# A change to a kernel

A Trainium2 kernel in raw Bass. Each change is traced through the code before it is run; then its result is given, and at the end why.

## The inputs

From the reference program:

~~~python
D_MODEL = 1024
BATCH = 1
SEQ = 512
DEPTH = 2
PLE_DIM = 256
HEAD_DIM = 64
N_Q_HEADS = 16
N_KV_HEADS = 4
Q_PER_KV = N_Q_HEADS // N_KV_HEADS
WINDOW = 128
BLOCK = 128
ROPE_THETA = 10000.0
ATT_Q = N_Q_HEADS * HEAD_DIM
ATT_KV = N_KV_HEADS * HEAD_DIM
RW_HEADS = 16
RW_HEAD = 64
RW_DIM = RW_HEADS * RW_HEAD
DECAY_RANK = 64
ICLR_RANK = 64
GATE_RANK = 160
RW_SHIFT_COLS = 3 * RW_DIM + DECAY_RANK + ICLR_RANK + GATE_RANK
D_IN = ATT_Q + 2 * ATT_KV + RW_SHIFT_COLS + 2 * D_MODEL
FFN_DIM = 2816
CONV_W = 3
NORM_EPS = 1e-6
GN_EPS = 64e-5
GRID_W = 64
CTX_LEN = 256
N_MIXERS = 3
Q_BLOCK = 128
ROPE_BASE = 10000.0
DIFF_DH = 64
DIFF_HEADS = D_MODEL // (2 * DIFF_DH)
GQA_DH = 128
GQA_HEADS = D_MODEL // GQA_DH
GQA_KV_HEADS = max(GQA_HEADS // 4, 1)
GQA_GROUP = GQA_HEADS // GQA_KV_HEADS
GLA_HEADS = 4
GLA_DK = D_MODEL // 2
GLA_DV = D_MODEL
GLA_DK_H = GLA_DK // GLA_HEADS
GLA_DV_H = GLA_DV // GLA_HEADS
GLA_GATE_RANK = 16
GLA_TAU = 16.0
GLA_CHUNK = 64
def setup_inputs(seed=0):
    out = dict(first_inputs(seed))
    for name, value in second_inputs(seed + 1).items():
        if name != "x":
            out[name + "_2"] = value
    return out
def setup_inputs(seed=0):
    import zlib
    import numpy as np
    out = dict(_drawn_inputs(seed))
    spreads = {}
    factors = {'att_sinks': 4.557,
     'rw_gn_b': 5.147,
     'conv_b': 4.876,
     'ctx_2': 3.694,
     'ada_b_2': 8.0,
     'norm1_g_2': 8.0,
     'norm2_g_2': 8.0,
     'diff_q_norm_2': 8.0,
     'diff_k_norm_2': 8.0,
     'diff_lambda_q1_2': 64.0,
     'diff_lambda_k1_2': 64.0,
     'diff_lambda_q2_2': 8.0,
     'diff_lambda_k2_2': 8.0,
     'diff_subln_2': 8.0,
     'gqa_q_norm_2': 8.0,
     'gqa_k_norm_2': 8.0}
    for name, (base, spread) in spreads.items():
        noise = np.random.default_rng([zlib.crc32(name.encode()), seed]).standard_normal(out[name].shape)
        drawn = base * np.exp(spread * noise) if base else spread * noise
        out[name] = jnp.asarray(drawn.astype(out[name].dtype))
    for name, factor in factors.items():
        out[name] = (out[name] * factor).astype(out[name].dtype)
    return out
~~~

## The kernel

This version passes the check below. Parts that the changes do not touch are left out, as marked.

~~~python
import numpy as np
import concourse.bass as bass
import concourse.mybir as mybir
F32 = mybir.dt.float32
F32R = mybir.dt.float32r
I32 = mybir.dt.int32
ALU = mybir.AluOpType
ACT = mybir.ActivationFunctionType
AX_X = mybir.AxisListType.X
P = 128
D = 1024
DT = D // P
S = 512
CTX = 256
T2 = S + CTX
# ... lines 16 to 22 left out
EPS = 1e-6
# ... lines 24 to 27 left out
PIECE = 8
# ... lines 29 to 35 left out
SEG1 = [(0, S)]
# ... lines 37 to 50 left out
for _n, _w in (("ada_b", 96), ("norm1", 16), ("norm2", 16), ("dq", 1), ("dk", 1), ("gq", 1), ("gk", 1),
               ("subln", 1), ("lam", 4), ("cond", 16)):
    COLS2[_n] = _at
    _at += _w
NC2 = _at
CONST = {}
_at = 0
# ... lines 58 to 64 stand in the diff
class Order:
    def __init__(self, names, late):
        self.count, self.n = {}, 0
        for c in range(NCH + 1):
            for name in names.split():
                if (c > 0) if name in late.split() else (c < NCH):
# ... lines 71 to 80 left out
class Sem:
    def __init__(self, nc, name):
        self.h, self.n = nc.alloc_semaphore(name), 0
    def take(self, k):
        base = self.n
        self.n += k
        return base
def go(*programs):
    for p in programs:
        if p is not None:
            for _ in p:
# ... lines 92 to 96 left out
class Prog:
    def __init__(self, nc, a):
        self.nc, self.a = nc, a
        self.T, self.V, self.A, self.G = nc.tensor, nc.vector, nc.scalar, nc.gpsimd
        self.views = {}
        self.ring = nc.alloc_sbuf_tensor("ring", [P, TURN, P], F32)
        self.hi = [nc.alloc_sbuf_tensor(f"whi{i}", [P, PIECE * P], F32R) for i in range(2)]
        self.lo = [nc.alloc_sbuf_tensor(f"wlo{i}", [P, PIECE * P], F32R) for i in range(2)]
# ... lines 105 to 111 stand in the diff
        self.x_spill = nc.dram_tensor("x_spill", [P, DT, S], F32)
        self.m_spill = nc.dram_tensor("m_spill", [P, DT, S], F32)
        self.h_spill = nc.dram_tensor("h_spill", [P, DT, S], F32)
        sem = lambda name: Sem(nc, name)
        self.s_fence = sem("fence")
        self.s_full = [sem(f"w_full{i}") for i in range(SLOTS)]
        self.s_cut_hi, self.s_cut_lo, self.s_mm, self.s_raw = sem("cut_hi"), sem("cut_lo"), sem("mm"), sem("raw")
        self.s_load, self.s_par, self.s_ple_in = sem("load"), sem("load_par"), sem("load_ple")
        self.s_st_x, self.s_ld_x, self.s_st_m, self.s_ld_m = sem("st_x"), sem("ld_x"), sem("st_m"), sem("ld_m")
        self.s_st_h, self.s_ld_h, self.s_out = sem("st_h"), sem("ld_h"), sem("st_out")
        self.s_vq, self.s_gq = sem("dve_seq"), sem("pool_seq")
# ... lines 123 to 129 stand in the diff
            for _ in range(tiles // PIECE):
                p = len(self.kinds)
                self.kinds.append(kind)
                self.cut_of.append(len(self.piece_of) if kind == "cut" else None)
                if kind == "cut":
                    self.piece_of.append(p)
# ... lines 136 to 139 left out
    def view(self, name, at, *shape, dt=F32):
        n = int(np.prod(shape))
        assert at + n <= BIG, (name, at, shape)
        if name in self.views:
            assert self.views[name][1:] == (at, shape), name
        else:
            t = self.nc.alloc_sbuf_tensor_at(name, [P, *shape], dt, offset=self.big_at + 4 * at)
            self.views[name] = (t, at, shape)
        return self.views[name][0]
    def c(self, name, w=128):
        return self.con[:, CONST[name]:CONST[name] + w]
# ... lines 151 to 154 left out
    def vdone(self):
        self.V.wait_ge(self.s_vq.h, self.s_vq.n)
    def vq(self, i):
        i.then_inc(self.s_vq.h, 1)
        self.s_vq.n += 1
# ... lines 160 to 174 left out
    def plan(self, n_steps, width=1):
        base, steps = self.s_mm.take(n_steps), []
        for i in range(n_steps):
            p, at = divmod(self.tile, PIECE)
            k = self.cut_of[p]
            steps.append(Step(p, k, at, width, at == 0, base + i + 1))
            if at + width == PIECE:
                self.cut_end[k] = base + i + 1
# ... lines 183 to 185 left out
    def plan_raw(self, n_steps, width=1):
        base, steps = self.s_raw.take(n_steps), []
# ... lines 188 to 200 left out
    def act_cuts(self, last):
        while self.act_cut <= last:
# ... lines 203 to 209 left out
            self.A.copy(self.hi[k % 2][:], raw).then_inc(self.s_cut_hi.h, 1)
            self.act_cut += 1
    def dve_cuts(self, last):
        while self.dve_cut <= last:
# ... lines 214 to 217 left out
            self.V.tensor_tensor(self.lo[k % 2][:], raw, self.hi[k % 2][:].bitcast(F32),
                                 ALU.subtract).then_inc(self.s_cut_lo.h, 1)
            self.dve_cut += 1
    def halves_of(self, st):
        if st.first:
            self.T.wait_ge(self.s_cut_lo.h, st.cut + 1)
        return self.hi[st.cut % 2][:, st.cols], self.lo[st.cut % 2][:, st.cols]
# ... lines 225 to 238 left out
    def column(self, steps, xh, xl, segs, banks, ready=None):
        T, ps = self.T, self.ps
        kt = len(steps)
        for q, st in enumerate(steps):
            hi, lo = self.halves_of(st)
            if ready:
                ready(q)
            for (c0, cw), b in zip(segs, banks):
                T.matmul(ps[:, b, 0:cw], hi, xh(q, c0, cw), start=q == 0, stop=False, skip_group_check=True)
                T.matmul(ps[:, b, 0:cw], hi, xl(q, c0, cw), start=False, stop=False, skip_group_check=True)
            for (c0, cw), b in zip(segs, banks):
# ... lines 250 to 343 stand in the diff
            for j in range(n):
                if ready:
                    ready(j)
                self.A.copy(hi(j), raw(j)).then_inc(self.s_hhi.h, 1)
            yield
        def dve():
            for j in range(n):
                self.V.wait_ge(self.s_hhi.h, b_hi + j + 1)
                self.V.tensor_tensor(lo(j), raw(j), hi(j).bitcast(F32), ALU.subtract).then_inc(self.s_hlo.h, 1)
# ... lines 353 to 355 left out
    def dense(self, cols, xh, xl, segs, banks_of, free, ready=None, pe_tick=None, act_tick=None,
              dve_tick=None, pool_tick=None):
        first = cols[0][0].cut
        def pe():
            for n, steps in enumerate(cols):
                free(n)
                self.column(steps, xh, xl, segs, banks_of(n), ready if n == 0 else None)
# ... lines 363 to 365 left out
        def act():
            self.act_cuts(min(first + 1, self.ahead(first)))
            for n, steps in enumerate(cols):
# ... lines 369 to 374 left out
        def dve():
            self.dve_cuts(min(first + 1, self.ahead(first)))
            for n, steps in enumerate(cols):
# ... lines 378 to 383 left out
        def pool():
            for n, steps in enumerate(cols):
# ... lines 386 to 393 left out
        sem = lambda name: Sem(self.nc, name)
# ... lines 395 to 416 left out
    def hybrid(self, layer):
        nc, T, V, A, G, ps = self.nc, self.T, self.V, self.A, self.G, self.ps
# ... lines 419 to 426 left out
        A.dma_start(self.x_spill.ap(), self.X[:, :, 0:S]).then_inc(self.s_st_x.h, 16)
# ... lines 428 to 452 left out
    def query_key_value(self, hh, hl, h_hi, h_lo, b_lo):
        T, V, A, G, ps = self.T, self.V, self.A, self.G, self.ps
# ... lines 455 to 465 left out
        dst = lambda n: q_[:, n, :] if n < DT else kk[:, n - DT, :]
# ... lines 467 to 478 left out
        def act_tick(n, value):
# ... lines 480 to 483 left out
            A.copy(raw[n % 2][:], ps[:, n % 4, :]).then_inc(self.s_raw_c.h, 1)
        def turn(n):
# ... lines 486 to 489 left out
            V.tensor_tensor(dst(n), t1[n % 2][:], t2[n % 2][:], ALU.add).then_inc(self.s_roped.h, 1)
# ... lines 491 to 498 left out
        def ready(q):
            T.wait_ge(self.s_nlo.h, b_lo + q + 1)
        go(*self.dense(cols, hh, hl, SEG1, lambda n: [n % 4], free, ready, pe_tick, act_tick, dve_tick, pool_tick))
        def pe():
            rot(n_out - 1)
            T.wait_ge(self.s_raw_c.h, b_raw + n_out)
            for q, st in enumerate(rows):
                hi, lo = self.halves_of(st)
                for tt in range(4):
# ... lines 508 to 510 left out
                    m = T.matmul(ps[:, tt, 0:256], h_lo[:, q, toks], hi, start=False, stop=q == DT - 1,
                                 skip_group_check=True)
                m.then_inc(self.s_mm.h, 1)
            yield
        def act():
# ... lines 516 to 519 left out
            A.copy(vt[:], ps[:, 0:4, 0:256]).then_inc(self.s_vt.h, 1)
# ... lines 521 to 529 left out
    def window_attention(self):
        T, V, A, G, ps, sml = self.T, self.V, self.A, self.G, self.ps, self.sml
# ... lines 532 to 538 left out
        N = len(steps)
# ... lines 540 to 548 left out
        def pe_scores(it):
# ... lines 550 to 553 left out
            for hh in range(4):
# ... lines 555 to 557 left out
                m = T.matmul(o, q_[rows, h // 2, n * P:(n + 1) * P], kdup[rows, g, k0:k0 + kw], start=True, stop=True,
                             skip_group_check=True)
# ... lines 560 to 572 left out
        def pe_values(it):
            n, g = steps[it]
            i, kw, bank = it % 2, width(n), 6 + it % 2
# ... lines 576 to 597 left out
        def act():
# ... lines 599 to 602 left out
            for it in range(N + 1):
                if it < N:
                    n, g = steps[it]
                    i, lo = it % 2, 256 - width(n)
# ... lines 607 to 626 left out
        def dve():
            for it in range(N + 1):
                if it < N:
                    n, g = steps[it]
                    i, kw, lo = it % 2, width(n), 256 - width(n)
                    mx, nm, sm, es = (stat(i, q) for q in range(4))
                    band = self.con[:, CONST["band"] + lo:CONST["band"] + 256].unsqueeze(1).to_broadcast([P, 2, kw])
# ... lines 634 to 664 left out
        def pool():
            for it in range(N):
                n, g = steps[it]
                i, kw, lo = it % 2, width(n), 256 - width(n)
# ... lines 669 to 674 left out
    def gated(self, what, hh, hl, src, hi_at, lo_at, dst, extra=None):
        T, V, A, ps = self.T, self.V, self.A, self.ps
# ... lines 677 to 711 left out
        _, act, dve, _ = self.dense(cols, None, None, SEG1, None, None, act_tick=act_tick, dve_tick=dve_tick)
        go(pe(), act, dve)
    def shifted(self, hh, hl):
        T, V, A, G, ps = self.T, self.V, self.A, self.G, self.ps
# ... lines 716 to 719 left out
        N = 3 + 3 * DT
# ... lines 721 to 741 left out
        def dve_tick(n, value):
            V.wait_ge(self.s_dd.h, b_dd + n + 1)
            dst = low[:, n, :] if n < 3 else rkv[:, n - 3, :]
# ... lines 745 to 753 left out
        at = CONST["sel"] + 14 - 2 * tile
        return self.con[:, at:at + 2 * DT]
    def make_spread(self, spread):
        self.G.tensor_copy(spread, self.c("ident")[0:2 * DT, 0:2 * DT].unsqueeze(2).to_broadcast(
            [2 * DT, 2 * DT, 64])).then_inc(self.s_spr.h, 1)
        return self.s_spr.take(1) + 1
    def recurrence_inputs(self):
        T, V, A, G, ps, sml = self.T, self.V, self.A, self.G, self.ps, self.sml
# ... lines 762 to 781 left out
        def pe_head(j):
            T.wait_ge(self.s_ksq.h, b_ksq + j + 1)
            T.matmul(ps[0:2 * DT, 6, :], self.head_rows(j), f[j][:], start=j == 0, stop=j == DT - 1,
                     skip_group_check=True).then_inc(self.s_ksum.h, 1)
# ... lines 786 to 811 left out
        def act():
# ... lines 813 to 815 left out
            for j, st in enumerate(steps):
# ... lines 817 to 819 left out
                A.activation(BB[:, j, :], ps[:, b0 + 1, :], ACT.Sigmoid,
                             bias=self.p1("a0", j)).then_inc(self.s_ia.h, 1)
# ... lines 822 to 843 left out
                V.tensor_tensor_scan(f[8 + j][:], self.con[:, CONST["segs"]:CONST["segs"] + S], AT[:, j, :], 0.0,
                                     ALU.mult, ALU.add).then_inc(self.s_lc.h, 1)
# ... lines 846 to 888 left out
    def recurrence(self):
# ... lines 890 to 901 left out
        base = [(pe[g], act[g], dve[g], pool[g]) for g in range(2)]
# ... lines 903 to 908 left out
        for _ in range(LAG):
            next(first)
            yield
        for _ in second:
            next(first, None)
            yield
    def scan_pe(self, g, m, ops, base):
        T, ps = self.T, self.ps
        ident = self.c("ident")
# ... lines 918 to 923 left out
        def product(bank, at, wide, *terms):
            for j in range(GP):
                for u in range(2):
                    rows = slice(64 * u, 64 * u + 64)
                    for n, (lt, rh) in enumerate(terms):
                        i = T.matmul(ps[rows, 4 * g + bank, at + j * wide:at + (j + 1) * wide], lt(rows, GP * g + j),
                                     rh(rows, GP * g + j), start=n == 0, stop=n == len(terms) - 1,
                                     skip_group_check=True)
# ... lines 932 to 941 left out
        X, Pw, Y = mat("zz", 0), mat("zz", 1), mat("zz", 2)
# ... lines 943 to 1023 left out
    def scan_act(self, g, m, ops, base):
        A, ps = self.A, self.ps
# ... lines 1026 to 1029 left out
        def one(bank):
# ... lines 1031 to 1033 left out
        for c in range(NCH + 1):
# ... lines 1035 to 1040 left out
            if new:
                pe(c, "tx")
                A.copy(m["zz"][:, mine, 0, :], one(2)).then_inc(sa, 1)
            yield
            if new:
                pe(c, "x2")
                A.wait_ge(self.s_sg2[g].h, base[3] + SCAN_POOL.after(c, "pw"))
                A.copy(m["zz"][:, mine, 0:3:2, :], two(0)).then_inc(sa, 1)
            yield
            if new:
                pe(c, "p2")
                A.copy(m["zz"][:, mine, 0:3:2, :], two(1)).then_inc(sa, 1)
            yield
            if new:
                pe(c, "p3")
                A.copy(m["zz"][:, mine, 2, :], one(0)).then_inc(sa, 1)
            if old:
                pe(c, "yy")
                A.copy(ops[:, mine, (c - 1) * CH:c * CH], one(1)).then_inc(sa, 1)
            yield
            yield
            if new:
                pe(c, "h")
                A.copy(m["hh"][:, mine, :, :], two(3)).then_inc(sa, 1)
            yield
            if new:
                pe(c, "h2")
                A.copy(m["h2"][:, mine, :], one(0)).then_inc(sa, 1)
            yield
            if new:
                pe(c, "tb")
                A.copy(m["bkt"][:, mine, :, :], two(0)).then_inc(sa, 1)
                pe(c, "tv")
                A.copy(m["vt"][:, mine, :], one(2)).then_inc(sa, 1)
    def scan_dve(self, g, m, base):
        V, ps = self.V, self.ps
# ... lines 1077 to 1079 left out
        def pe(c, name):
            V.wait_ge(self.s_sp[g].h, base[0] + SCAN_PE.after(c, name))
        def one(bank):
# ... lines 1083 to 1089 left out
        for c in range(NCH + 1):
# ... lines 1091 to 1099 left out
            if old:
                pe(c, "u")
                V.tensor_copy(m["u"][:, mine, :], one(3)).then_inc(sv, 1)
            yield
            if new:
                pe(c, "p2")
                V.wait_ge(self.s_sg2[g].h, base[3] + SCAN_POOL.after(c, "pw"))
                V.tensor_tensor(Pw, one(2), Pw, ALU.add).then_inc(sv, 1)
            yield
            if new:
                pe(c, "p3")
                V.tensor_tensor(Pw, one(3), Pw, ALU.add).then_inc(sv, 1)
            yield
            if new:
                pe(c, "p4")
                V.tensor_tensor(Pw, one(2), Pw, ALU.add).then_inc(sv, 1)
            if old:
                pe(c, "st")
                V.tensor_tensor(m["st"][:, mine, :], one(0), m["st"][:, mine, :], ALU.add).then_inc(sv, 1)
                V.wait_ge(sv, base[2] + SCAN_DVE.after(c, "st"))
# ... lines 1120 to 1124 left out
            if new:
                pe(c, "q")
                V.tensor_copy(Pw, one(1)).then_inc(sv, 1)
            yield
            if new:
                pe(c, "w1")
                V.tensor_tensor(Pw, one(2), Pw, ALU.add).then_inc(sv, 1)
# ... lines 1132 to 1134 left out
            if new:
                pe(c, "w2")
                V.wait_ge(sv, base[2] + SCAN_DVE.after(c, "w1"))
                V.tensor_tensor(m["pf"][:, mine, :], one(1), Pw, ALU.add).then_inc(sv, 1)
    def scan_pool(self, g, m, base):
        G = self.G
        mine = slice(GP * g, GP * g + GP)
        eye = self.c("eye64", CH).unsqueeze(1).to_broadcast([P, GP, CH])
        for c in range(NCH + 1):
            yield
            yield
            if c < NCH:
                G.wait_ge(self.s_sa[g].h, base[1] + SCAN_ACT.after(c, "tx"))
                G.tensor_tensor(m["zz"][:, mine, 1, :], m["zz"][:, mine, 0, :], eye,
                                ALU.add).then_inc(self.s_sg2[g].h, 1)
            for _ in range(7):
                yield
    def recurrence_out(self):
        T, V, A, G, ps = self.T, self.V, self.A, self.G, self.ps
        (Y, _, _), BON = self.r_k_v(), self.X
# ... lines 1155 to 1162 left out
        b_mean, b_sub, b_sq, b_sum = (s.take(DT) for s in (self.s_ymean, self.s_ysub, self.s_ysq, self.s_ysum))
# ... lines 1164 to 1166 left out
        def pe_head(j):
            T.wait_ge(self.s_ysq.h, b_sq + j + 1)
            T.matmul(ps[0:2 * DT, 6, :], self.head_rows(j), f[j][:], start=j == 0, stop=j == DT - 1,
                     skip_group_check=True).then_inc(self.s_ysum.h, 1)
        def pe():
# ... lines 1172 to 1179 left out
            for j in range(DT):
                if j >= 2:
                    T.wait_ge(self.s_ygate.h, b_gate + j - 1)
                T.matmul(ps[:, 2 + j % 2, :], self.raw_of(steps[2 * j]), low[:, 1, :], start=True, stop=False,
                         skip_group_check=True).then_inc(self.s_raw.h, 1)
                T.matmul(ps[:, 2 + j % 2, :], self.raw_of(steps[2 * j + 1])[0:32, :], low[0:32, 2, :], start=False,
                         stop=True, skip_group_check=True).then_inc(self.s_raw.h, 1)
# ... lines 1187 to 1194 left out
        def act():
            for j in range(DT):
                A.wait_ge(self.s_ysub.h, b_sub + j + 1)
                A.activation(f[j][:], Y[:, j, :], ACT.Square).then_inc(self.s_ysq.h, 1)
            A.wait_ge(self.s_rv1.h, b_rv1 + 1)
            A.activation(rv, rv, ACT.Sqrt).then_inc(self.s_rv2.h, 1)
# ... lines 1201 to 1205 left out
        def dve():
            for j in range(DT):
                V.wait_ge(self.s_ymean.h, b_mean + j + 1)
                V.tensor_tensor(Y[:, j, :], Y[:, j, :], ps[:, j % 2, :], ALU.subtract).then_inc(self.s_ysub.h, 1)
            V.wait_ge(self.s_ysum.h, b_sum + DT)
            V.tensor_scalar(rv, ps[0:2 * DT, 6, :], 1.0 / HD, GN_EPS, ALU.mult, ALU.add).then_inc(self.s_rv1.h, 1)
            V.wait_ge(self.s_rv2.h, b_rv2 + 1)
            V.reciprocal(rv, rv).then_inc(self.s_rv.h, 1)
            for j in range(DT):
# ... lines 1215 to 1217 left out
                V.tensor_scalar(Y[:, j, :], Y[:, j, :], self.p1("gn_w", j), self.p1("gn_b", j), ALU.mult,
                                ALU.add).then_inc(self.s_yaff.h, 1)
# ... lines 1220 to 1223 left out
        def pool():
            for j in range(DT):
                G.wait_ge(self.s_yaff.h, b_aff + j + 1)
                G.tensor_tensor(Y[:, j, :], Y[:, j, :], BON[:, j, 0:S], ALU.add).then_inc(self.s_ybon.h, 1)
# ... lines 1228 to 1230 left out
    def mix_and_project(self):
        T, V, A, G, ps = self.T, self.V, self.A, self.G, self.ps
        H, (Y, _, _) = self.view("h", 6144, DT, S), self.r_k_v()
        MA = self.view("ma", A1 + 4096, DT, S)
        A.dma_start(MA[:], self.m_spill.ap()).then_inc(self.s_ld_m.h, 16)
        A.dma_start(self.X[:, :, 0:S], self.x_spill.ap()).then_inc(self.s_ld_x.h, 16)
        self.s_ld_m.take(16)
        self.s_ld_x.take(16)
# ... lines 1239 to 1241 left out
        mix, Z = self.view("mix", A1 + 12288, DT, S), self.view("z", A1 + 8192, DT, S)
# ... lines 1243 to 1255 left out
            if n >= 4:
                T.wait_ge(self.s_z.h, b_z + n - 3)
        def act_tick(n, value):
            A.wait_ge(self.s_mm.h, value)
            A.copy(Z[:, n, :], ps[:, n % 4, :]).then_inc(self.s_z.h, 1)
        go(*self.dense(cols, lambda q, c0, cw: m_hi[:, q, c0:c0 + cw], lambda q, c0, cw: m_lo[:, q, c0:c0 + cw], SEG1,
                       lambda n: [n % 4], free, lambda q: T.wait_ge(self.s_hlo.h, b_half + q + 1), act_tick=act_tick))
        V.wait_ge(self.s_z.h, b_z + DT)
        G.wait_ge(self.s_ld_x.h, self.s_ld_x.n)
        b_add = self.add_normed(Z, lambda j: self.p1("post", j), 7, TMP,
# ... lines 1266 to 1274 stand in the diff
        h_lo = self.view("h3_lo", 6144, DT, S, dt=F32R)
        AC, ZF = self.view("ac", A1, FT, S), self.view("zf", A1 + FT * S, DT, S)
        ub = [self.view(f"u{i}", TF + i * 520, 520) for i in range(4)]
        cv = [self.view(f"cv{i}", TF + 2080 + i * S, S) for i in range(4)]
        self.fence()
        for u in ub:
            self.vq(V.memset(u[:, 0:2], 0.0))
# ... lines 1282 to 1287 left out
        def act_tick(n, value):
# ... lines 1289 to 1295 left out
            A.copy(ub[i][:, 2:S + 2], ps[:, n % 4, :]).then_inc(self.s_u.h, 1)
# ... lines 1297 to 1299 left out
        def dve_tick(n, value):
# ... lines 1301 to 1305 left out
            self.vq(V.tensor_scalar(cv[i][:], ub[i][:, 2:S + 2], self.p1("cw", 88 + at), self.p1("cb", at), ALU.mult,
                                    ALU.add))
            self.vdone()
            self.vq(V.scalar_tensor_tensor(cv[i][:], ub[i][:, 1:S + 1], self.p1("cw", 44 + at), cv[i][:], ALU.mult,
                                           ALU.add))
            self.vdone()
            V.scalar_tensor_tensor(cv[i][:], ub[i][:, 0:S], self.p1("cw", at), cv[i][:], ALU.mult,
                                   ALU.add).then_inc(self.s_conv.h, 1)
# ... lines 1314 to 1320 left out
        go(*self.dense(cols, lambda q, c0, cw: h_hi[:, q, c0:c0 + cw], lambda q, c0, cw: h_lo[:, q, c0:c0 + cw], SEG1,
# ... lines 1322 to 1331 left out
        def act_tick(n, value):
            A.wait_ge(self.s_mm.h, value)
            A.copy(ZF[:, n, :], ps[:, n % 4, :]).then_inc(self.s_z.h, 1)
        go(*self.dense(cols, lambda q, c0, cw: a_hi[:, q, c0:c0 + cw], lambda q, c0, cw: a_lo[:, q, c0:c0 + cw], SEG1,
# ... lines 1336 to 1338 left out
        self.ffn_add = self.add_normed(ZF, lambda j: self.p1("fpost", j), 7, TF,
                                       lambda j: A.wait_ge(self.s_z.h, b_z + j + 1))
    def layer_embedding(self, layer):
        T, V, A, G, ps = self.T, self.V, self.A, self.G, self.ps
# ... lines 1343 to 1345 left out
        loaded = self.s_ple_in.take(16) + 16
        A.wait_ge(self.s_ple_in.h, loaded)
        V.wait_ge(self.s_ple_in.h, loaded)
        p_hi = self.view("pe_hi", A1 + 5120, 2, S, dt=F32R)
        p_lo = self.view("pe_lo", A1 + 6144, 2, S, dt=F32R)
        x_hi = self.view("x_hi", A1 + 18560, DT, S, dt=F32R)
# ... lines 1352 to 1358 stand in the diff
        b_gate, b_ple = self.s_pgate.take(DT), self.s_ple.take(DT)
        def pe():
            for n, st in enumerate(cols):
                j, g = divmod(n, 2)
                if j >= 2:
                    T.wait_ge(*((self.s_pgate.h, b_gate + j - 1) if g else (self.s_ple.h, b_ple + j - 1)))
                if g:
                    self.column(st, lambda q, c0, cw: x_hi[:, q, c0:c0 + cw], lambda q, c0, cw: x_lo[:, q, c0:c0 + cw],
                                SEG1, [n % 4], (lambda q: T.wait_ge(self.s_hlo.h, b_xh + q + 1)) if j == 0 else None)
                else:
                    self.column(st, lambda q, c0, cw: p_hi[:, q, c0:c0 + cw], lambda q, c0, cw: p_lo[:, q, c0:c0 + cw],
                                SEG1, [n % 4], (lambda q: T.wait_ge(self.s_hlo.h, b_ph + q + 1)) if j == 0 else None)
# ... lines 1371 to 1383 left out
        _, act, dve, _ = self.dense(cols, None, None, SEG1, None, None, act_tick=act_tick, dve_tick=dve_tick)
# ... lines 1385 to 1390 left out
        sem = lambda name: Sem(self.nc, name)
# ... lines 1392 to 1402 left out
    def second_views(self):
        self.H2 = self.view("hm", 6144, DT, T2)
        self.h2_hi = self.view("hm_hi", A2 + 18432, DT, T2, dt=F32R)
        self.h2_lo = self.view("hm_lo", 6144, DT, T2, dt=F32R)
        self.Q2, self.K2, self.O2 = (self.view(n, A2 + i * 6144, DT, T2) for n, i in (("q2", 0), ("k2", 1), ("o2", 3)))
        self.VTM = self.view("v2", A2 + 2 * 6144, 6, D)
        self.spread2 = self.view("spread2", TB2 + 6144, 2 * DT, 64)[0:2 * DT]
        self.mods = self.sml[:, 100:196].rearrange("p (s c) -> p s c", c=2)
        self.gs = self.sml[:, 196:228]
        self.cond = self.sml[:, 228:244]
        self.lam = self.sml[:, 244:252]
        self.h2h = lambda q, c0, cw: self.h2_hi[:, q, c0:c0 + cw]
        self.h2l = lambda q, c0, cw: self.h2_lo[:, q, c0:c0 + cw]
    def modulation(self, layer):
        T, V, A, ps = self.T, self.V, self.A, self.ps
# ... lines 1418 to 1428 left out
        def pe():
            T.wait_ge(self.s_cond.h, 1)
            for n in range(12):
                if n >= 2:
                    T.wait_ge(self.s_mrow.h, b_row + n - 1)
                for q in range(DT):
                    T.matmul(ps[0:2, n % 2, :], condv[:, q, :], self.raw_of(steps[DT * n + q]), start=q == 0,
                             stop=q == DT - 1, skip_group_check=True).then_inc(self.s_raw.h, 1)
# ... lines 1437 to 1440 left out
        def act():
            for n in range(12):
# ... lines 1443 to 1445 left out
                A.copy(row[n % 2], ps[0:2, n % 2, :]).then_inc(self.s_mrow.h, 1)
# ... lines 1447 to 1466 left out
    def values_token_major(self, width, n_rows):
        T, A, ps = self.T, self.A, self.ps
# ... lines 1469 to 1471 left out
        def pe():
            for r in range(n_rows):
                if r > 0:
                    T.wait_ge(self.s_v2.h, b_v + r)
                for q in range(DT):
                    hi, lo = self.halves_of(steps[r * DT + q])
                    for tt in range(6):
# ... lines 1479 to 1481 left out
                        m = T.matmul(o, self.h2_lo[:, q, toks], hi, start=False, stop=q == DT - 1,
                                     skip_group_check=True)
# ... lines 1484 to 1505 left out
        self.G.tensor_copy(self.spread2, self.c("ident")[0:2 * DT, 0:2 * DT].unsqueeze(2).to_broadcast(
            [2 * DT, 2 * DT, 64])).then_inc(self.s_spr.h, 1)
# ... lines 1508 to 1510 left out
    def project_heads(self, q_segs, n_k, gains, rot, sel, width, ready):
        T, V, A, G, ps, con = self.T, self.V, self.A, self.G, self.ps, self.con
        n_q = DT
        N = n_q + n_k
        e_spr = self.make_spread2()
        segs = lambda n: q_segs if n < n_q else SEG2
        tile = lambda n: self.Q2[:, n, :] if n < n_q else self.K2[:, n - n_q, :]
        gain = lambda n: gains[0] if n < n_q else gains[1]
        wd = lambda n: sum(c for _, c in segs(n))
# ... lines 1520 to 1523 left out
        sq = [self.view(f"hsq{i}", TB2 + i * T2, T2) for i in range(2)]
# ... lines 1525 to 1527 left out
        b_pc, b_sq, b_sum = self.s_pcopy.take(N), self.s_hsq.take(N), self.s_hsum.take(N)
        b_var, b_root, b_rows = self.s_hvar.take(2), self.s_hroot.take(2), self.s_hrows.take(2)
# ... lines 1530 to 1543 left out
        def head_sum(n):
            at = CONST[sel] + 14 - 2 * local(n)
            T.wait_ge(self.s_hsq.h, b_sq + n + 1)
            if n == n_q:
                T.wait_ge(self.s_hvar.h, b_var + 1)
# ... lines 1549 to 1648 left out
        _, act, dve, pool = self.dense(cols, None, None, None, None, None, act_tick=act_tick, dve_tick=dve_tick,
                                       pool_tick=pool_tick)
        go(pe(), act, dve, pool)
    def attention(self, steps, parts, scale, combine, values, out):
        T, V, A, ps, sml = self.T, self.V, self.A, self.ps, self.sml
        N, NP = len(steps), len(parts(steps[0]))
# ... lines 1655 to 1662 left out
        def scores_of(s, q):
            bank = 2 * ((s * NP + q) % 2)
# ... lines 1665 to 1747 left out
    def project_out(self, segs):
        T, V, ps = self.T, self.V, self.ps
        wd = sum(c for _, c in segs)
# ... lines 1751 to 1757 left out
        T, V, ps = self.T, self.V, self.ps
# ... lines 1759 to 1774 left out
    def swiglu(self, segs, b_lo):
        T, V, A, ps = self.T, self.V, self.A, self.ps
        wd = sum(c for _, c in segs)
# ... lines 1778 to 1824 left out
        T, V, A, ps, lam = self.T, self.V, self.A, self.ps, self.lam
# ... lines 1826 to 1862 left out
    def norm_outputs(self):
        T, V, A, ps, con = self.T, self.V, self.A, self.ps, self.con
# ... lines 1865 to 1867 left out
        sq = [self.view(f"hsq{i}", TB2 + i * T2, T2) for i in range(2)]
        b_sq, b_sum, b_spr, b_scl = (s.take(DT) for s in (self.s_hsq, self.s_hsum, self.s_hspr, self.s_scaled))
        b_var, b_root, b_rows = self.s_hvar.take(1), self.s_hroot.take(1), self.s_hrows.take(1)
        def pe():
            T.wait_ge(self.s_spr.h, e_spr)
            for h in range(DT):
                at = CONST["sel_all"] + 14 - 2 * h
                T.wait_ge(self.s_hsq.h, b_sq + h + 1)
# ... lines 1876 to 1888 left out
        def act():
            for h in range(DT):
                if h >= 2:
                    A.wait_ge(self.s_hsum.h, b_sum + h - 1)
                A.activation(sq[h % 2][:], O2[:, h, :], ACT.Square).then_inc(self.s_hsq.h, 1)
            A.wait_ge(self.s_hvar.h, b_var + 1)
            A.activation(rows, rows, ACT.Sqrt).then_inc(self.s_hroot.h, 1)
            yield
        def dve():
# ... lines 1898 to 1901 left out
            V.wait_ge(self.s_hroot.h, b_root + 1)
            V.reciprocal(rows, rows).then_inc(self.s_hrows.h, 1)
# ... lines 1904 to 1912 left out
    def gqa_layer(self):
        T, V = self.T, self.V
# ... lines 1915 to 1917 left out
        self.A.wait_ge(self.s_nhi.h, self.s_nhi.n)
        self.load_tables("tab128")
        self.project_heads(SEG1, 2, (self.p2("gq"), self.p2("gk")), self.c("rot_ax128"), "sel_all", 128,
                           lambda q: T.wait_ge(self.s_nlo.h, b_lo + q + 1))
# ... lines 1922 to 1932 left out
    def start(self):
        T, V, A, G, con, tab = self.T, self.V, self.A, self.G, self.con, self.tab
        self.X = self.view("x", 0, DT, T2)
        A.dma_start(con[:], self.a["con"]).then_inc(self.s_load.h, 16)
        A.dma_start(tab[:].bitcast(I32)[:, 0, :], self.a["pos"]).then_inc(self.s_load.h, 16)
        A.dma_start(self.X[:, :, 0:S], self.a["x"]).then_inc(self.s_load.h, 16)
        A.dma_start(self.X[:, :, S:T2], self.a["ctx"]).then_inc(self.s_load.h, 16)
# ... lines 1940 to 1951 left out
        self.vq(V.tensor_scalar(ang, ang, con[:, CONST["invf"]:CONST["invf"] + 1], None, ALU.mult))
        for n, (which, shift) in enumerate(((1, 0.0), (0, 0.25))):
# ... lines 1954 to 1970 left out
    def whole(self):
        T, V, A, G = self.T, self.V, self.A, self.G
# ... lines 1973 to 1988 left out
        A.dma_start(self.a["out"], self.X[:, :, 0:S]).then_inc(self.s_out.h, 16)
# ... lines 1990 to 1992 left out
def key_segments(s0, s1):
    out = []
    for c0, cw, b in ((0, S, 0), (S, CTX, 1)):
        lo, hi = max(s0, c0), min(s1, c0 + cw)
# ... lines 1997 to 2007 left out
    return np.concatenate(cols, axis=1).reshape(-1, P, P)
# ... lines 2009 to 2012 left out
def _constants():
    con = np.zeros((P, NCONST), np.float32)
    def put(name, m):
        con[:, CONST[name]:CONST[name] + m.shape[1]] = m
    eye = np.eye(P, dtype=np.float32)
    blk = np.kron(np.eye(2), np.ones((64, 64)))
    put("ident", eye)
    put("ones_d", np.full((P, P), 1.0 / D))
    put("ones_128", np.full((P, P), 1.0 / P))
    put("blk", blk)
    put("blk_64", blk / 64)
# ... lines 2024 to 2031 left out
    put("rot_nx", rot(P, 64, 32))
    put("rot_ax64", rot(P, 32, 16))
    put("rot_ax128", rot(P, 64, 32))
# ... lines 2035 to 2037 left out
    put("m_ba", two(np.concatenate([s <= t, (s < t) & same], axis=1)))
    put("m_ka", two(np.concatenate([s <= t, s < t], axis=1)))
    put("m_offT", two((s < t) & ~same))
    put("eye64", two(s == t))
    seg = np.ones((P, S))
    seg[:, ::CH] = 0
    put("segs", seg)
    q, kk = np.meshgrid(np.arange(P), np.arange(2 * P), indexing="ij")
    dist = q + P - kk
    put("band", np.where((dist >= 0) & (dist < P), 0.0, NEG))
    half = HD // 2
    inv = np.power(np.float32(10000.0), -np.arange(half, dtype=np.float32) / half)
    sel = np.zeros((P, 30))
    sel[:64, 14] = 1
    sel[64:, 15] = 1
    put("sel", sel)
# ... lines 2054 to 2059 stand in the diff
    half = dh // 2
    inv = np.float32(10000.0) ** (-np.arange(0, half, 2, dtype=np.float32) / np.float32(half))
    pos = np.arange(S)
    r = (pos // 64).astype(np.float32)[:, None] * inv[None]
    c = (pos % 64).astype(np.float32)[:, None] * inv[None]
    ang = np.concatenate([r, r, c, c], axis=-1).astype(np.float32)
    n = P // dh
    return np.stack([np.tile(np.cos(ang).T, (n, 1)), np.tile(np.sin(ang).T, (n, 1))], axis=1).astype(np.float32)
def layout(i):
    f = {n: np.asarray(v) for n, v in i.items()}
    ws = []
    for l in range(L):
        w = f["w_in"][l]
        c = np.cumsum([0, 1024, 256, 256, 3072, 64, 64, 160, 1024, 1024])
        q, kk, v, rkv, wd, ad, gd, ga, gb = (w[:, c[n]:c[n + 1]] for n in range(9))
        ws += [_tiles(q), _tiles(kk), _rows(v, 2), _inter(ga, f["w_o_att"][l])]
        low = np.concatenate([wd, ad, gd, _zeros(D, 96)], axis=1)
# ... lines 2077 to 2095 left out
    assert n == sum(tiles for tiles, _ in STREAM)
# ... lines 2097 to 2154 left out
~~~

## The check

Each version is built for the chip and then run in the instruction-level simulator with its race detector on. The run must end, and the outputs must be finite and agree with the reference within bounds. A version can fail by a data race, a semaphore race, a deadlock, NaN or inf, wrong values, a read of memory that it has not written, or a refusal by the build. The simulator fills memory that was never written with NaN and refuses most reads of bytes that still belong to an earlier tile. The race detector takes semaphore waits and drains, with what follows from them, as order. Queue order serves between TensorE's matmuls and transposes, except in the row-tile case below; on another engine it does not order a compute instruction's write after an earlier compute instruction's read, whatever the distance. It also counts as data races, when nothing orders them, two engines on one PSUM bank and 32-partition quadrant, reads included; two matmuls from different row tiles of one tiling mode into one bank and quadrant; and two Pool instructions in which different Q7 cores both read or both write the same 16 partitions, the cores being counted from each operand's start partition. A wait on an engine's compute instruction covers its earlier compute instructions. Most reads of SBUF or PSUM bytes last written under another tensor's name are refused, padding included.

## Change 1, to the kernel above

~~~diff
--- before.py
+++ after.py
@@ -58,7 +58,7 @@
 for _n, _w in (("ident", 128), ("ones_d", 128), ("ones_128", 128), ("blk", 128), ("blk_64", 128),
                ("rot_nx", 128), ("rot_ax64", 128), ("rot_ax128", 128), ("m_ba", 128), ("m_offT", 64),
                ("m_ka", 128), ("eye64", 64), ("segs", 512),
-               ("band", 256), ("invf", 1), ("sel", 30), ("sel_all", 30)):
+               ("band", 256), ("invf", 1), ("sel", 30), ("sel_all", 30), ("eps", 1)):
     CONST[_n] = _at
     _at += _w
 NCONST = _at
@@ -105,7 +105,8 @@
         self.con = nc.alloc_sbuf_tensor("con", [P, NCONST], F32)
         self.tab = nc.alloc_sbuf_tensor("tab", [P, 2, S], F32)
         self.par = nc.alloc_sbuf_tensor("par", [P, max(NC1, NC2)], F32)
-        self.sml = nc.alloc_sbuf_tensor("sml", [P, 640], F32)
+        self.sml = nc.alloc_sbuf_tensor("sml", [P, 320], F32)
+        self.inv = nc.alloc_sbuf_tensor("inv", [P, T2 // 4], F32)
         self.big = nc.alloc_sbuf_tensor("big", [P, BIG], F32)
         self.big_at = nc.lookup_mloc(self.big).addr
         self.ps = nc.alloc_psum_tensor("ps", [P, 8, 512], F32)
@@ -123,7 +124,7 @@
         self.s_sq, self.s_sqm, self.s_var, self.s_root = sem("sq"), sem("sq_mm"), sem("var"), sem("root")
         self.s_rsq = sem("rsq")
         self.s_normed, self.s_nhi, self.s_nlo, self.s_xadd = sem("normed"), sem("n_hi"), sem("n_lo"), sem("x_add")
-        self.s_zn = sem("z_normed")
+        self.s_zn, self.s_xadv = sem("z_normed"), sem("x_add_dve")
         self.s_hhi, self.s_hlo = sem("half_hi"), sem("half_lo")
         self.kinds, self.cut_of, self.piece_of = [], [], []
         for tiles, kind in STREAM:
@@ -250,94 +251,116 @@
                 m = T.matmul(ps[:, b, 0:cw], lo, xh(q, c0, cw), start=False, stop=q == kt - 1,
                              skip_group_check=True)
             m.then_inc(self.s_mm.h, 1)
-    def stats_pe(self, b_sq, n, segs, banks, ones, sq):
+    def stats_pe(self, b_sq, b_root, n, wd, banks, sq):
+        T, ps, w = self.T, self.ps, wd // 4
         for j in range(n):
-            self.T.wait_ge(self.s_sq.h, b_sq + j + 1)
-            for (c0, cw), b in zip(segs, banks):
-                m = self.T.matmul(self.ps[:, b, 0:cw], ones, sq(j % 2)[:, c0:c0 + cw], start=j == 0, stop=j == n - 1,
-                                  skip_group_check=True)
+            T.wait_ge(self.s_sq.h, b_sq + j + 1)
+            for g in range(4):
+                m = T.matmul(ps[32 * g:32 * g + 32, banks[0], 0:w], self.c("ones_d", 32), sq(j % 2)[:, g * w:(g + 1) * w],
+                             start=j == 0, stop=j == n - 1, skip_group_check=True)
             m.then_inc(self.s_sqm.h, 1)
-    def stats_act(self, b_sqm, b_var, n, src, sq, rs, ready=None):
+        T.wait_ge(self.s_root.h, b_root + 1)
+        for g in range(4):
+            one = CONST["ident"] + 32 * g
+            pick = self.con[:, one:one + 1].to_broadcast([P, P])
+            for c0 in range(g * w, (g + 1) * w, 64):
+                m = T.matmul(ps[:, banks[c0 // S], c0 % S:c0 % S + 64], pick,
+                             self.inv[:, c0 - g * w:c0 - g * w + 64], start=True, stop=True, skip_group_check=True)
+        m.then_inc(self.s_rsq.h, 1)
+    def stats_act(self, b_sqm, n, wd, bank, src, sq, ready=None):
+        A, w = self.A, wd // 4
+        A.activation(self.sml[:, 300:301], self.c("eps", 1), ACT.Sqrt)
         for j in range(n):
             if ready:
                 ready(j)
             if j >= 2:
-                self.A.wait_ge(self.s_sqm.h, b_sqm + j - 1)
-            self.A.activation(sq(j % 2), src(j), ACT.Square).then_inc(self.s_sq.h, 1)
-        self.A.wait_ge(self.s_var.h, b_var + 1)
-        self.A.activation(rs, rs, ACT.Sqrt).then_inc(self.s_root.h, 1)
-    def stats_dve(self, b_sqm, b_root, n, segs, banks, rs):
-        self.V.wait_ge(self.s_sqm.h, b_sqm + n)
-        for (c0, cw), b in zip(segs, banks):
-            i = self.V.tensor_scalar(rs[:, c0:c0 + cw], self.ps[:, b, 0:cw], EPS, None, ALU.add)
-        i.then_inc(self.s_var.h, 1)
-        self.V.wait_ge(self.s_root.h, b_root + 1)
-        self.V.reciprocal(rs, rs).then_inc(self.s_rsq.h, 1)
+                A.wait_ge(self.s_sqm.h, b_sqm + j - 1)
+            A.activation(sq(j % 2), src(j), ACT.Square).then_inc(self.s_sq.h, 1)
+        A.wait_ge(self.s_sqm.h, b_sqm + n)
+        A.activation(self.inv[:, 0:w], self.ps[:, bank, 0:w], ACT.Sqrt, bias=self.c("eps", 1)).then_inc(self.s_var.h, 1)
+    def stats_dve(self, b_var, wd):
+        self.V.wait_ge(self.s_var.h, b_var + 1)
+        self.V.reciprocal(self.inv[:, 0:wd // 4], self.inv[:, 0:wd // 4]).then_inc(self.s_root.h, 1)
     def norm_to(self, dst, segs, gain, banks, tmp_at, hi, lo, shift=None, ready=None):
-        A, V = self.A, self.V
+        A, V, ps = self.A, self.V, self.ps
         wd = sum(c for _, c in segs)
         sqs = [self.view(f"n_sq{tmp_at}_{wd}_{i}", tmp_at + i * wd, wd) for i in range(2)]
-        rs = self.view(f"n_rs{tmp_at}_{wd}", tmp_at + 2 * wd, wd)[:]
         sq = lambda i: sqs[i][:]
-        b_sq, b_sqm, b_var = self.s_sq.take(DT), self.s_sqm.take(DT), self.s_var.take(1)
-        b_root, b_rsq = self.s_root.take(1), self.s_rsq.take(1)
+        b_sq, b_sqm, b_rsq = self.s_sq.take(DT), self.s_sqm.take(DT), self.s_rsq.take(1)
+        b_var, b_root = self.s_var.take(1), self.s_root.take(1)
         b_norm, b_hi, b_lo = self.s_normed.take(DT), self.s_nhi.take(DT), self.s_nlo.take(DT)
         def pe():
-            self.stats_pe(b_sq, DT, segs, banks, self.c("ones_d"), sq)
+            self.stats_pe(b_sq, b_root, DT, wd, banks, sq)
             yield
         def act():
-            self.stats_act(b_sqm, b_var, DT, lambda j: self.X[:, j, 0:wd], sq, rs, ready)
+            self.stats_act(b_sqm, DT, wd, banks[0], lambda j: self.X[:, j, 0:wd], sq, ready)
             for j in range(DT):
                 A.wait_ge(self.s_normed.h, b_norm + j + 1)
-                A.copy(hi[:, j, 0:wd], dst[:, j, 0:wd]).then_inc(self.s_nhi.h, 1)
-            yield
+                if shift is None:
+                    i = A.copy(hi[:, j, 0:wd], dst[:, j, 0:wd])
+                else:
+                    for si, (c0, cw) in enumerate(segs):
+                        i = A.activation(hi[:, j, c0:c0 + cw], dst[:, j, c0:c0 + cw], ACT.Identity, bias=shift(j, si))
+                i.then_inc(self.s_nhi.h, 1)
+            yield
+        def lower(j):
+            V.wait_ge(self.s_nhi.h, b_hi + j + 1)
+            if shift is None:
+                i = V.tensor_tensor(lo[:, j, 0:wd], dst[:, j, 0:wd], hi[:, j, 0:wd].bitcast(F32), ALU.subtract)
+            else:
+                for si, (c0, cw) in enumerate(segs):
+                    i = V.scalar_tensor_tensor(lo[:, j, c0:c0 + cw], dst[:, j, c0:c0 + cw], shift(j, si),
+                                               hi[:, j, c0:c0 + cw].bitcast(F32), ALU.add, ALU.subtract)
+            i.then_inc(self.s_nlo.h, 1)
         def dve():
-            self.stats_dve(b_sqm, b_root, DT, segs, banks, rs)
+            self.stats_dve(b_var, wd)
             V.wait_ge(self.s_rsq.h, b_rsq + 1)
             for j in range(DT):
                 for si, (c0, cw) in enumerate(segs):
                     i = V.scalar_tensor_tensor(dst[:, j, c0:c0 + cw], self.X[:, j, c0:c0 + cw], gain(j, si),
-                                               rs[:, c0:c0 + cw], ALU.mult, ALU.mult)
-                    if shift is not None:
-                        self.vq(i)
-                        self.vdone()
-                        i = V.tensor_scalar(dst[:, j, c0:c0 + cw], dst[:, j, c0:c0 + cw], shift(j, si), None, ALU.add)
+                                               ps[:, banks[si], 0:cw], ALU.mult, ALU.mult)
                 i.then_inc(self.s_normed.h, 1)
-            for j in range(DT):
-                V.wait_ge(self.s_nhi.h, b_hi + j + 1)
-                V.tensor_tensor(lo[:, j, 0:wd], dst[:, j, 0:wd], hi[:, j, 0:wd].bitcast(F32),
-                                ALU.subtract).then_inc(self.s_nlo.h, 1)
+                if j >= 1:
+                    lower(j - 1)
+            lower(DT - 1)
             yield
         go(pe(), act(), dve())
         return b_lo
     def add_normed(self, Z, gain, bank, tmp_at, ready=None):
-        V, G = self.V, self.G
+        V, G, ps = self.V, self.G, self.ps
         sqs = [self.view(f"z_sq{tmp_at}_{i}", tmp_at + i * S, S) for i in range(2)]
-        rs = self.view(f"z_rs{tmp_at}", tmp_at + 2 * S, S)[:]
         sq = lambda i: sqs[i][:]
-        b_sq, b_sqm, b_var = self.s_sq.take(DT), self.s_sqm.take(DT), self.s_var.take(1)
-        b_root, b_rsq = self.s_root.take(1), self.s_rsq.take(1)
-        b_zn, b_add = self.s_zn.take(DT), self.s_xadd.take(DT)
+        b_sq, b_sqm, b_rsq = self.s_sq.take(DT), self.s_sqm.take(DT), self.s_rsq.take(1)
+        b_var, b_root = self.s_var.take(1), self.s_root.take(1)
+        b_zn, b_add, b_adv = self.s_zn.take(DT), self.s_xadd.take(DT // 2), self.s_xadv.take(DT // 2)
         def pe():
-            self.stats_pe(b_sq, DT, SEG1, [bank], self.c("ones_d"), sq)
+            self.stats_pe(b_sq, b_root, DT, S, [bank], sq)
             yield
         def act():
-            self.stats_act(b_sqm, b_var, DT, lambda j: Z[:, j, :], sq, rs, ready)
+            self.stats_act(b_sqm, DT, S, bank, lambda j: Z[:, j, :], sq, ready)
             yield
         def dve():
-            self.stats_dve(b_sqm, b_root, DT, SEG1, [bank], rs)
+            self.stats_dve(b_var, S)
             V.wait_ge(self.s_rsq.h, b_rsq + 1)
-            for j in range(DT):
-                V.scalar_tensor_tensor(Z[:, j, :], Z[:, j, :], gain(j), rs, ALU.mult,
-                                       ALU.mult).then_inc(self.s_zn.h, 1)
+            for j in range(0, DT, 2):
+                for i in (j + 1, j):
+                    V.scalar_tensor_tensor(Z[:, i, :], Z[:, i, :], gain(i), ps[:, bank, :], ALU.mult,
+                                           ALU.mult).then_inc(self.s_zn.h, 1)
+                V.wait_ge(self.s_zn.h, b_zn + j + 2)
+                V.tensor_tensor(self.X[:, j, 0:S], self.X[:, j, 0:S], Z[:, j, :], ALU.add).then_inc(self.s_xadv.h, 1)
             yield
         def pool():
-            for j in range(DT):
-                G.wait_ge(self.s_zn.h, b_zn + j + 1)
+            for j in range(1, DT, 2):
+                G.wait_ge(self.s_zn.h, b_zn + j)
                 G.tensor_tensor(self.X[:, j, 0:S], self.X[:, j, 0:S], Z[:, j, :], ALU.add).then_inc(self.s_xadd.h, 1)
             yield
         go(pe(), act(), dve(), pool())
-        return b_add
+        return b_add, b_adv
+    def x_added(self, eng, base, j):
+        if j % 2:
+            eng.wait_ge(self.s_xadd.h, base[0] + j // 2 + 1)
+        else:
+            eng.wait_ge(self.s_xadv.h, base[1] + j // 2 + 1)
     def halves(self, n, raw, hi, lo, ready=None):
         b_hi, b_lo = self.s_hhi.take(n), self.s_hlo.take(n)
         def act():
@@ -1266,9 +1289,9 @@
                                 lambda j: A.wait_ge(self.s_z.h, b_z + j + 1))
         h_hi = self.view("h3_hi", A1 + 19488, DT, S, dt=F32R)
         h_lo = self.view("h3_lo", 6144, DT, S, dt=F32R)
-        V.wait_ge(self.s_xadd.h, b_add + DT)
+        self.x_added(V, b_add, DT - 1)
         self.norm_to(H, SEG1, lambda j, si: self.p1("fpre", j), [6], A1 + 24000, h_hi, h_lo,
-                     ready=lambda j: A.wait_ge(self.s_xadd.h, b_add + j + 1))
+                     ready=lambda j: self.x_added(A, b_add, j))
     def conv_ffn(self):
         T, V, A, G, ps = self.T, self.V, self.A, self.G, self.ps
         h_hi = self.view("h3_hi", A1 + 19488, DT, S, dt=F32R)
@@ -1352,7 +1375,7 @@
         x_lo = self.view("x_lo", A1 + 22656, DT, S, dt=F32R)
         b_ph = self.halves(2, lambda j: PE_[:, j, :], lambda j: p_hi[:, j, :], lambda j: p_lo[:, j, :])
         b_xh = self.halves(DT, lambda j: self.X[:, j, 0:S], lambda j: x_hi[:, j, :], lambda j: x_lo[:, j, :],
-                           lambda j: A.wait_ge(self.s_xadd.h, self.ffn_add + j + 1))
+                           lambda j: self.x_added(A, self.ffn_add, j))
         gt = [self.view(f"pgt{i}", TF + i * S, S) for i in range(2)]
         steps = self.plan(10 * DT)
         cols = [c for n in range(DT) for c in (steps[10 * n:10 * n + 2], steps[10 * n + 2:10 * n + 10])]
@@ -2054,6 +2077,7 @@
     sel_all = np.zeros((P, 30))
     sel_all[:, 14:16] = 1
     put("sel_all", sel_all)
+    put("eps", np.full((P, 1), EPS))
     put("invf", np.tile(inv, 4)[:, None])
     return con
 def _axial(dh):
~~~

### Trace

1. The hunks in order.
 - `CONST` gains "eps" (1 column), so `con` grows by 4 bytes per partition.
 - `sml` shrinks from 640 to 320 words. `inv` [P, 192] is new.
 - Semaphore `s_xadv` is new.
 - `stats_pe` makes 32-column sums into four quadrants of `banks[0]`, then broadcast matmuls from `inv` into `banks`.
 - `stats_act` adds a Sqrt of eps into `sml[:, 300:301]` and takes the root from PSUM into `inv`.
 - `stats_dve` is a reciprocal on `inv`.
 - `norm_to` reads the inverse root from PSUM, moves the shift into the hi and lo steps, and interleaves `lower`.
 - `add_normed` splits the X additions: even j on DVE, odd j on Pool.
 - `x_added` replaces three waits. `_constants` fills "eps".

2. Space. Before: 640 words. After: 320 + 192 + 1 = 513. The total drops. The printed `sml` columns end at 252, below 300. Other `sml` columns lie in lines left out.

3. Sums in `stats_pe`. For wd=512, w=128: g=0 writes partitions 0-31 from sq columns 0:128, and g=3 writes partitions 96-127 from 384:512. For wd=768, w=192: g=3 takes 576:768. Does `start=True` at g=1 clear the bits of g=0? The Trainium skill's PSUM page says the zero region is the bank times the quadrants written, so each of the four groups keeps its own bits. K is 128 throughout, so there are no differing row tiles. Output starts 0/32/64/96 are legal column tiles.

4. Broadcast. `pick` is column 32g of the identity repeated 128 times, so every output row equals `inv[32g, n]`. For w=192, g=2: c0=384, 448, 512; the last goes to `banks[1]`, column 0. A 64-wide piece never crosses 512. The largest `inv` column is 192, its width. All 128 rows of `inv[:, 0:w]` are written by ACT first, so zero times NaN cannot occur. Each `start=True` clears bits but leaves data, and nothing accumulates afterwards.

5. Does PE overwrite `banks[0]` while ACT reads it? ACT's read increments `s_var`, DVE waits for it and increments `s_root`, and PE waits `b_root + 1`. That chain closes it. DVE then reads PSUM after `s_rsq`, which sits on the last matmul. MATMULs complete in order, so it covers the rest.

6. Each `scalar_tensor_tensor` has one tensor from PSUM, legal on DVE. The Sqrt bias is [P,1] fp32, also legal. The warm-up write to `sml[:, 300:301]` repeats per norm. ACT's wait on `s_sqm` covers PE's wait on `s_sq`, whose increment comes after the warm-up, so successive writes are ordered.

7. The norm's banks are now read by DVE until the last j, and `lower` releases `b_lo + 1` early. Can the next column hit them? In the printed call the bank is 6, while the following dense uses `n % 4`. A first column whose `ready` waits for `b_lo + q + 1` waits for `b_lo + 8` before it ends, and by then all bank reads are over; the dense after the printed call has no such wait and stands behind the fence in `conv_ffn`. The second layer's norm banks are in lines left out.

8. Order in `norm_to`. `lower(0)` runs after norm 1 and waits for `b_hi + 1`, which ACT gives only after `b_norm + 1`. "h" and "h3_lo" share offset 6144 with the same shape, as do "hm" and "hm_lo". So `lower(j)` overwrites only dst tile j, after ACT has read it. With a shift, hi = round(dst + shift) and lo = (dst + shift) - hi, the old value. ACT's reads of `shift` follow a wait on `s_normed`, which covers DVE's earlier instructions and waits. In the second layer dst without its shift is destroyed by lo, so it has no later reader.

9. `add_normed` counts. Trip j=0: Z1 gives b_zn+1 and Z0 gives b_zn+2; DVE waits b_zn+2 and adds X0. Pool j=1 waits b_zn+1, which is Z1. Trip j=4: Z5 gives +5, and Pool j=5 waits +5. Trip j=6: Z7 gives +7, Z6 gives +8. `s_xadd` and `s_xadv` each take 4 and receive 4. `x_added` for j=7 waits base0+4, and for j=6 base1+4. All agree.

10. Readers after the add. In `mix_and_project`, V waits for all Pool additions. ACT waits per tile, and DVE's later X reads follow ACT's squares via `s_var`. In `layer_embedding`, DVE reads X after `s_hhi`, which follows ACT's `x_added`. Closed.

11. What of X before the add? In `mix_and_project` X is reloaded: `A.dma_start(self.X[:, :, 0:S], self.x_spill.ap()).then_inc(self.s_ld_x.h, 16)`. Just before the add stand `V.wait_ge(self.s_z.h, b_z + DT)` and `G.wait_ge(self.s_ld_x.h, self.s_ld_x.n)`. Only Pool waits for the load. Formerly only Pool touched X here, so that was enough. Now DVE runs `V.tensor_tensor(self.X[:, j, 0:S], self.X[:, j, 0:S], Z[:, j, :], ALU.add)` for j = 0, 2, 4, 6.

12. Does anything else carry the load's completion to DVE? Its waits on this path are `s_z` (ACT copies), `s_var` (ACT), `s_rsq` (PE) and its own `s_zn`. ACT issued the DMA but no printed line makes it wait for it, and PE does not either. Pool's wait reaches DVE only through `s_xadd` at `self.x_added(V, b_add, DT - 1)`, after DVE's additions. `s_ld_m` belongs to another DMA. The Trainium skill's DMA page says that completion is not FIFO per issuing engine and that only the full semaphore count means the data has landed. So the load's write of X tiles 0, 2, 4, 6 and DVE's read and write of them are unordered.

13. Lines 1239-1241 and 1243-1255 are left out. A V wait on `s_ld_x` there would close this, but a separate late wait for Pool alone suggests that Pool was the only consumer provided for. The diff adds none.

14. The FFN add has no reload: X was last written by the previous add, which DVE already waited for. It is clean.

15. Weighing: arithmetic, counts and PSUM order hold. The one fault is the unwaited reload of X before DVE's new even-tile additions. In time the load would probably have landed, so values may be right, but a detector that takes only waits and drains, with what follows from them, as order on this path should report it. The forecast is a data race.

Verdict before the run: it fails with a data race (chance of passing: 15 in 100).

### Result

The version failed with a data race.

~~~text
RaceCondition: Single-core race (core 0)
READ(x_49) without proper synchronization with prior op WRITE(x_49) that updates ld_x to 16, but this READ only waited on ld_x >= 0. The prior op is SDMA packets on HWDGE queue of Activation (qActDynamicHW) engines 0,1,2,3,4,5,6,7,8,9,10,11,12,13,14,15 (#10 on engine 0).
Prior Instruction I-8751 : ACT DMACopy out=[dt.float32@x_49_set:[[6144, 128], [768, 8], [1, 512]]] in=[dt.float32@x_spill_set:[[512, 1024], [1, 1], [1, 512]]] queue=qActDynamicHW mode=Copy oob_is_err=True cce_op=AluOpType.bypass single_packet=False ant_dge_precooked=False  update:S[ld_x]+=16
Current Instruction I-9763 : DVE TensorTensor wait:S[z_normed]>=2 out=[dt.float32@x_49_set:[[6144, 128], [1, 512]]] in=[dt.float32@x_49_set:[[6144, 128], [1, 512]], dt.float32@z_8756_set:[[4096, 128], [1, 512]]] op=AluOpType.add  update:S[x_add_dve]++1
~~~

## Trying a fix

Steps 11 and 12 found it. I-8751 is the reload of X that raises `ld_x` to 16; I-9763 is DVE's first even-tile addition, which waited only for `z_normed` >= 2 and so had `ld_x` >= 0. DVE needs its own wait for the load.

~~~diff
--- before.py
+++ after.py
@@ -1285,4 +1285,5 @@
                        lambda n: [n % 4], free, lambda q: T.wait_ge(self.s_hlo.h, b_half + q + 1), act_tick=act_tick))
         V.wait_ge(self.s_z.h, b_z + DT)
+        V.wait_ge(self.s_ld_x.h, self.s_ld_x.n)
         G.wait_ge(self.s_ld_x.h, self.s_ld_x.n)
         b_add = self.add_normed(Z, lambda j: self.p1("post", j), 7, TMP,
~~~

DVE now waits for the same full count as Pool before `add_normed`, so the reload precedes every even-tile read and write. The load was issued earlier and does not depend on this addition, so no deadlock is expected; no count or space changes. The FFN addition has no reload. The remaining risk is a second fault in the later norms, above all those of the second layer, whose banks and callers are left out. A pass is likelier than not. Chance of passing: 80 in 100.

The patched version passed the check.

The run confirms that with DVE's own wait on `s_ld_x` the patched version passes the check, and it reported no second fault in the later norms; it was not run on a chip. The patch cures the fault and keeps the split of the additions. Placed ahead of `add_normed`, the wait also holds back DVE's reciprocal and first Z products, which do not touch X, so that overlap with the load is given up.

## Why change 1 failed

The deciding rule is the Trainium skill's, in its DMA page: only the full semaphore count means that all the data has landed. Before the change Pool made all eight additions behind its own wait, and ACT and DVE reached the new X only through `s_xadd`, which follows that wait. On a chip nothing enforces the order either, so DVE could add to stale bytes, or the DMA could overwrite a sum.

The trace in hindsight. The forecast of a data race was right, and steps 11 and 12 decided it. Recounted: four increments each on `s_xadd` and `s_xadv`, 513 words against 640, and pieces at 384, 448 and 512 for w = 192. Step 6 is false where it gives each `scalar_tensor_tensor` a tensor from PSUM: the one in `lower` reads only `dst`, `shift` and `hi`, all in SBUF, which is legal too. Step 13 rested on left-out lines; `ld_x >= 0` settles that no hidden wait helped DVE. Steps 2 and 7 left the other `sml` columns and the second layer's banks open; the patched version keeps both arrangements and passes, so under the checker they are clean. Step 15's remark that values may be right was not tested.

To carry over. When work on a buffer moves from one engine to another, list the DMA loads that the old engine alone waited for, and check that the new engine waits for their full count, directly or through another semaphore, before its first access.
